# A change to a kernel

A Trainium2 kernel in Tile. Each change is traced through the code before it is run; then its result is given, and at the end why.

## The reference

~~~python
import numpy as np
def setup_inputs():
    batch, heads, seq, dim = (8, 12, 1024, 64)
    return {'Q': np.random.randn(batch, heads, seq, dim).astype(np.float32), 'K': np.random.randn(batch, heads, seq, dim).astype(np.float32), 'V': np.random.randn(batch, heads, seq, dim).astype(np.float32), 'stride': 64}
def reference(Q: np.ndarray, K: np.ndarray, V: np.ndarray, stride: int) -> np.ndarray:
    batch, heads, seq, dim = Q.shape
    scale = 1.0 / np.sqrt(dim)
    result = np.zeros_like(V)
    for i in range(seq):
        attend_positions = np.arange(0, seq, stride)
        q = Q[:, :, i:i + 1, :].copy()
        k = K[:, :, attend_positions, :].copy()
        v = V[:, :, attend_positions, :].copy()
        scores = np.einsum('bhqd,bhkd->bhqk', q, k) * scale
        weights = np.exp(scores - np.max(scores, axis=-1, keepdims=True))
        weights = weights / (np.sum(weights, axis=-1, keepdims=True) + 1e-10)
        result[:, :, i, :] = np.einsum('bhqk,bhkd->bhqd', weights, v)[:, :, 0, :]
    return result.astype(np.float32)
import numpy as _np_drawn
_drawn = setup_inputs
def setup_inputs():
    _np_drawn.random.seed(228257001)
    return _drawn()
~~~

## The kernel

This version passes the check below.

~~~python
import dataclasses
import math
from contextlib import ExitStack
import concourse.bass as bass
import concourse.tile as tile
from concourse import bass_utils, mybir
from concourse._compat import with_exitstack
FP32 = mybir.dt.float32
BF16 = mybir.dt.bfloat16
I16 = mybir.dt.int16
I32 = mybir.dt.int32
AF = mybir.ActivationFunctionType
ALU = mybir.AluOpType
def _ap_with(ap: bass.AP, new_ap, extra_offset: int = 0) -> bass.AP:
    return dataclasses.replace(
        ap, ap=[list(p) for p in new_ap], offset=ap.offset + extra_offset
    )
def _copy(nc, out: bass.AP, in_: bass.AP):
    sides = [
        mybir.BassSymbolicTensorAccessPattern(
            ap=side.ap, dtype=side.dtype, bass_ap=side,
            is_dma=True, for_custom_bir_dma=True,
        )
        for side in (in_, out)
    ]
    return nc.sync.add_instruction(
        mybir.InstDMACopy(
            name=nc.get_next_instruction_name(), engine=mybir.EngineType.SP,
            ins=sides[:1], outs=sides[1:], queue="qSPDynamicHW",
            mode="Copy",
        )
    )
class Program:
    ENGINES = ("PE", "DVE", "ACT", "POOL", "SP")
    def __init__(self, nc, tc):
        self.nc, self.tc, self.ops = nc, tc, []
        self.writer, self.readers = {}, {}
    def op(self, engine, fn, reads=(), writes=(), after=(), lane=None, gate=None, gates=()):
        i = len(self.ops)
        deps, own = set(after), set()
        for k in reads:
            deps.add(self.writer.get(k))
            own.add(self.writer.get(k))
        for k in writes:
            deps.update(self.readers.get(k, ()))
            deps.add(self.writer.get(k))
            own.add(self.writer.get(k))
        deps.discard(None)
        for k in reads:
            self.readers.setdefault(k, []).append(i)
        for k in writes:
            self.writer[k], self.readers[k] = i, []
        self.ops.append(dict(
            engine=engine, fn=fn, lane=lane or engine, deps=deps, own=own,
            gate=gate, gates=gates,
        ))
        return i
    def plan(self):
        known = {e: {} for e in self.ENGINES}
        before = {e: {} for e in self.ENGINES}
        signals = set()
        carriers = {}
        for i, o in enumerate(self.ops):
            if o["gate"]:
                carriers.setdefault(o["gate"], []).append(i)
        def learn(e, d):
            for k, v in self.ops[d]["done"].items():
                known[e][k] = max(known[e].get(k, -1), v)
        for i, o in enumerate(self.ops):
            e, waits = o["engine"], []
            if e == "PE":
                for gate, n in o["gates"]:
                    assert carriers[gate][n - 1] < i, (i, gate, n)
                    learn(e, carriers[gate][n - 1])
            for d in sorted(o["deps"], reverse=True):
                p = self.ops[d]
                if p["lane"] == e and (e == "PE" or d not in o["own"]):
                    continue
                if known[e].get(p["lane"], -1) >= d:
                    continue
                assert e != "PE", ("PE needs more gates", i, d, p["lane"])
                while self.ops[d]["gate"]:
                    assert any(self.ops[j]["lane"] == p["lane"] for j in range(d + 1, i)), (i, o, d, p)
                    d = next(j for j in range(d + 1, i) if self.ops[j]["lane"] == p["lane"])
                waits.append(d)
                learn(e, d)
            o["waits"] = waits
            signals.update(waits)
            done = dict(known[e])
            if o["lane"] == e:
                for k, v in before[e].items():
                    done[k] = max(done.get(k, -1), v)
                before[e] = done
            done[o["lane"]] = i
            o["done"] = done
        counts = {}
        for i, o in enumerate(self.ops):
            transfer = o["lane"] != o["engine"]
            o["step"] = 16 if transfer else int(i in signals or o["engine"] == "PE")
            if o["gate"]:
                assert not transfer and i not in signals
                o["step"] = 0
            if o["step"]:
                counts[o["lane"]] = counts.get(o["lane"], 0) + o["step"]
            o["count"] = counts.get(o["lane"], 0)
        return counts, list(carriers)
    def emit(self, pe):
        nc = self.nc
        engines = {
            "PE": nc.tensor, "DVE": nc.vector, "ACT": nc.scalar,
            "POOL": nc.gpsimd, "SP": nc.sync,
        }
        counts, names = self.plan()
        sems = {lane: self.tc.alloc_semaphore(f"at_{lane}") for lane in counts}
        gates = {name: self.tc.alloc_semaphore(f"gate_{name}") for name in names}
        with self.tc.tile_critical(no_gpsimd_drain=True):
            for o in self.ops:
                if o["engine"] == "PE":
                    continue
                for d in o["waits"]:
                    p = self.ops[d]
                    engines[o["engine"]].wait_ge(sems[p["lane"]], p["count"])
                r = o["fn"]()
                if o["gate"]:
                    r.then_inc(gates[o["gate"]], 1)
                elif o["step"]:
                    r.then_inc(sems[o["lane"]], o["step"])
            for lane, n in counts.items():
                if lane.startswith("out"):
                    nc.sync.wait_ge(sems[lane], n)
            pe(sems["PE"], gates)
@with_exitstack
def kernel_body(
    ctx: ExitStack,
    tc: tile.TileContext,
    Q: bass.AP,
    K: bass.AP,
    V: bass.AP,
    stride: int,
    out: bass.AP,
):
    nc = tc.nc
    B, H, S, D = Q.shape
    NK = S // stride
    scale = 1.0 / math.sqrt(D)
    P = 128
    HG = 4
    NG = B * H // HG
    NC = NG // 2
    SD = S * D
    KW = P + NK
    TURN = 4
    assert B * H == NG * HG and S == 1024 and D == 64 and NK == 16 and NG % TURN == 0
    QBUFS = 10
    OBUFS = 8
    sb = ctx.enter_context(tc.tile_pool(name="sb", bufs=1))
    ps = ctx.enter_context(tc.tile_pool(name="ps", bufs=1, space=bass.MemoryType.PSUM))
    edge = sb.tile([P, 32], FP32, name="edge")
    k_raw = sb.tile([P, NC, D], FP32, name="k_raw")
    v_raw = sb.tile([P, NC, D], FP32, name="v_raw")
    k_bf = sb.tile([P, NC, D], BF16, name="k_bf")
    identity = sb.tile([P, P], BF16, name="identity")
    qn = [sb.tile([P, 32 * D], FP32, name=f"qn{i}") for i in range(QBUFS)]
    qb = [sb.tile([P, 32 * D], BF16, name=f"qb{i}") for i in range(2)]
    out_sb = [sb.tile([P, 4, 8, D], FP32, name=f"out_sb{i}") for i in range(OBUFS)]
    qt = [sb.tile([P, 32 * D], BF16, name=f"qt{i}") for i in range(2)]
    rec = [sb.tile([P, 8, 4], FP32, name=f"rec{i}") for i in range(2)]
    w_all = sb.tile([P, 2, 8, P], BF16, name="w_all")
    v_all = sb.tile([P, 4, 4 * D + 4], BF16, name="v_all")
    w_bufs, v_bufs = [w_all[:, i] for i in range(2)], [v_all[:, i] for i in range(4)]
    k_t = sb.tile([P, NG + 1, 2, KW], BF16, name="k_t")
    k_r = sb.tile([P, NC, D], BF16, name="k_r")
    v_bf = sb.tile([P, NC, D], BF16, name="v_bf")
    v_rep = sb.tile([P, NC, 2, D], BF16, name="v_rep")
    perm_v = sb.tile([P, 2, 2, 2, 2, NK], BF16, name="perm_v")
    s_sel = sb.tile([P, 4], BF16, name="s_sel")
    mask = sb.tile([P, 4, D], BF16, name="mask")
    sc_ps = [ps.tile([P, 512], FP32, name=f"sc{i}") for i in range(2)]
    o_ps = [ps.tile([P, 3, 512], FP32, name=f"o{i}") for i in range(2)]
    prog = Program(nc, tc)
    op = prog.op
    stored = {}
    blocks = ((0, 3), (3, 2), (5, 3))
    def load(g):
        n = P if g < 2 else 32
        op("SP", lambda: _copy(
            nc, qn[g % QBUFS],
            _ap_with(Q, [[HG * SD // n, n], [1, HG * SD // n]], g * HG * SD),
        ), writes=[f"qn{g % QBUFS}{h}" for h in range(2)], lane=f"q{g % QBUFS}")
    kv_src = [[stride * D, P], [2 * HG * SD, NC], [1, D]]
    def load_rows(name, tile_, src):
        op("SP", lambda: nc.sync.dma_start(tile_, _ap_with(src, kv_src)),
           writes=[name], lane=name)
    load_rows("k_raw", k_raw, K)
    load(0)
    load_rows("v_raw", v_raw, V)
    for g in range(1, QBUFS):
        load(g)
    op("POOL", lambda: nc.gpsimd.memset(identity, 0.0), writes=["identity"])
    op("POOL", lambda: nc.gpsimd.affine_select(
        out=identity, in_=identity, compare_op=ALU.not_equal, fill=1.0, base=0,
        pattern=[[-1, P]], channel_multiplier=1,
    ), reads=["identity"], writes=["identity"])
    id_v = identity.rearrange("p (c b a k) -> p c b a k", c=2, b=2, a=2)
    for c in range(2):
        for a in range(2):
            op("POOL", lambda c=c, a=a: nc.gpsimd.tensor_copy(
                out=perm_v[:, c, a],
                in_=id_v[:, c, :, a].unsqueeze(2).to_broadcast([P, 2, 2, NK]),
            ), reads=["identity"], writes=[f"perm{c}{a}"])
    op("DVE", lambda: nc.vector.memset(k_t, 0.0),
       writes=[f"k_t{m}{c}{s}" for m in range(2) for c in range(2) for s in range(4)],
       gate="scaled")
    op("DVE", lambda: nc.vector.memset(w_all, 0.0),
       writes=[f"w{i}{a}" for i in range(2) for a in range(2)], gate="scaled")
    op("DVE", lambda: nc.vector.tensor_reduce(
        out=s_sel, in_=identity.rearrange("p (h s k) -> p s h k", h=2, s=4),
        op=ALU.max, axis=mybir.AxisListType.XY,
    ), reads=["identity"], writes=["s_sel"])
    op("POOL", lambda: nc.gpsimd.tensor_copy(
        out=v_all[:, :, 4 * D :], in_=s_sel.unsqueeze(1).to_broadcast([P, 4, 4])
    ), reads=["s_sel"], writes=["ones"])
    op("POOL", lambda: nc.gpsimd.tensor_copy(
        out=mask, in_=s_sel.unsqueeze(2).to_broadcast([P, 4, D])
    ), reads=["s_sel"], writes=["mask"])
    halves = (slice(0, 4), slice(4, NC))
    def key_rows(m):
        part = halves[m]
        op("ACT", lambda: nc.scalar.copy(k_bf[:, part], k_raw[:, part]),
           reads=["k_raw"], writes=[f"k_bf{m}"])
        op("DVE", lambda: nc.vector.transpose(
            k_r[:, part].rearrange("p n d -> p (n d)").bitcast(I32),
            k_bf[:, part].rearrange("p n d -> p (n d)").bitcast(I32),
        ), reads=[f"k_bf{m}"], writes=[f"k_r{m}"])
    def keys(m, c, s):
        part = halves[m]
        src, dst, col = 32 * (2 * c + s % 2), 32 * (2 * (s % 2) + s // 2), NK + 32 * s
        e, fn = ("POOL", nc.gpsimd.tensor_copy) if m == 0 and s >= 2 else ("ACT", nc.scalar.copy)
        op(e, lambda: fn(
            k_t[dst : dst + 32, 2 * part.start + c : 2 * part.stop : 2, :, col : col + NK],
            k_r[src : src + 32, part].rearrange(
                "p n (a k f) -> p a n f k", a=2, f=2
            )[:, s // 2],
        ), reads=[f"k_r{m}"] + ["mask", "turn"] * (e == "POOL"),
           writes=[f"k_t{m}{c}{s}"] + ["turn"] * (e == "POOL"), gate="copied" if (m, c, s) == (0, 1, 1) else None)
    def value_sums(n):
        rows = o_ps[n][:, 0:2, 0 : NC // 2 * D].rearrange("p c (n d) -> p c n d", d=D)
        for c in range(2):
            r = nc.tensor.matmul(
                rows[:, c], lhsT=perm_v[:, c].rearrange("p a b e k -> p (a b e k)"),
                rhs=v_bf[:, 6 * n : 6 * n + 6], start=True, stop=True,
            )
        return r
    def value_rows(n):
        op("PE", None, reads=["v_bf"] + [f"perm{c}{a}" for c in range(2) for a in range(2)],
           writes=[f"o{n}"], gates=[("value", 1)])
        rows = o_ps[n][:, 0:2, 0 : NC // 2 * D].rearrange("p c (n d) -> p c n d", d=D)
        op("DVE", lambda: nc.vector.tensor_copy(
            out=v_rep[:, 6 * n : 6 * n + 6].rearrange("p n c d -> p c n d"), in_=rows
        ), reads=[f"o{n}"], writes=[f"v_rep{n}"])
    def values(g):
        v = v_bufs[g % 4]
        op("POOL", lambda: nc.gpsimd.tensor_tensor(
            out=v[:, 0 : 4 * D].rearrange("p (s d) -> p s d", s=4), in0=mask,
            in1=v_rep[:, g // 2, g % 2].unsqueeze(1).to_broadcast([P, 4, D]),
            op=ALU.mult,
        ), reads=["mask", "v_rep0", "v_rep1"], writes=[f"v{g % 4}"], gate="masked")
    half = 16 * D
    def cast(g):
        q, b = qn[g % QBUFS], qb[g % 2]
        op("ACT", lambda: nc.scalar.copy(b[:, half:], q[:, half:]),
           reads=[f"qn{g % QBUFS}1"], writes=[f"qb{g % 2}1"])
        op("POOL", lambda: nc.gpsimd.tensor_copy(out=b[:, 0:half], in_=q[:, 0:half]),
           reads=[f"qn{g % QBUFS}0"] + [f"qb{g % 2}1"] * (g >= 3) + ["turn"] * (g < 2),
           writes=[f"qb{g % 2}0"] + ["turn"] * (g < 2))
    def transpose(g):
        k_in = {0: "00", 1: "01", 8: "10", 9: "11"}.get(g)
        op("DVE", lambda: nc.vector.transpose(qt[g % 2].bitcast(I32), qb[g % 2].bitcast(I32)),
           reads=[f"qb{g % 2}0", f"qb{g % 2}1"] + [f"k_t{k_in}{s}" for s in range(4) if k_in],
           writes=[f"qt{g % 2}"], gate="turned")
    def scores(g):
        s = g % 2
        op("PE", None,
           reads=[f"qt{g % 2}"] + [f"k_t{int(min(g, NG - 1) >= 8)}{g % 2}{i}" for i in range(4)],
           writes=[f"sc{s}0", f"sc{s}1"], gates=[("turned", g + 1)])
        if g == NG:
            return
        sc, w = sc_ps[s], w_bufs[g % 2]
        for a in range(2):
            wa = w[64 * a : 64 * a + 64]
            op("ACT", lambda a=a, wa=wa: nc.scalar.activation(
                out=_ap_with(wa, [wa.ap[0], [P, 8], [1, 2], [2, 32]], extra_offset=64 * a),
                in_=sc[64 * a : 64 * a + 64].rearrange("p (t x q) -> p t x q", t=8, x=2),
                func=AF.Exp, bias=0.0, scale=scale,
            ), reads=[f"sc{s}{a}"], writes=[f"w{g % 2}{a}"], gate="raised" if a else None,
               after=[stored[g - OBUFS]] if a and g >= OBUFS else [])
    def outputs(g, c):
        t = (3 * g + c) % 2
        o_buf, o_key, to_key = o_ps[t], f"o{t}", f"out{g % OBUFS}{c}"
        i0, n = blocks[c]
        op("PE", None, reads=[f"w{g % 2}0", f"w{g % 2}1", f"v{g % 4}", "ones"], writes=[o_key],
           gates=[
               [("raised", g + 1), ("masked", g + 1), ("scaled", 2 * g + 2)],
               [("copied", g + 1)], [("scaled", 2 * g + 3)],
           ][c])
        slot = out_sb[g % OBUFS]
        r = rec[g % 2][:, i0 : i0 + n]
        o = o_buf[:, 0:n, 0 : 4 * D].rearrange("p i (s d) -> p i s d", s=4)
        to = slot[:, :, i0 : i0 + n].rearrange("p s i d -> p i s d")
        by = r.unsqueeze(3).to_broadcast([P, n, 4, D])
        r_key = f"rec{g % 2}{c}"
        sums = op("DVE", lambda: nc.vector.reciprocal(r, o_buf[:, 0:n, 4 * D : 4 * D + 4]),
                  reads=[o_key], writes=[r_key])
        if c < 2:
            op("DVE", lambda: nc.vector.tensor_tensor(out=to, in0=o, in1=by, op=ALU.mult),
               reads=[o_key, r_key], writes=[to_key], gate="scaled")
        else:
            op("ACT", lambda: nc.scalar.copy(to, o), reads=[o_key], writes=[to_key, f"copy{g}"],
               after=[sums])
            op("POOL", lambda: nc.gpsimd.tensor_tensor(out=to, in0=to, in1=by, op=ALU.mult),
               reads=[to_key, r_key], writes=[to_key])
    def store(g):
        o = out_sb[g % OBUFS]
        stored[g] = op("SP", lambda: _copy(
            nc,
            _ap_with(out, [[16 * D, P], [2 * SD, 2], [1, 16 * D]], g * HG * SD),
            _ap_with(o, [o.ap[0], [1, 1], [1, 32 * D]]),
        ), reads=[f"out{g % OBUFS}{c}" for c in range(3)], lane=f"out{g % OBUFS}")
    key_rows(0)
    for s in range(4):
        keys(0, 0, s)
    cast(0)
    transpose(0)
    for s in range(4):
        keys(0, 1, s)
    scores(0)
    cast(1)
    op("POOL", lambda: nc.gpsimd.tensor_copy(out=v_bf, in_=v_raw), reads=["v_raw"],
       writes=["v_bf"], gate="value")
    value_rows(0)
    transpose(1)
    value_rows(1)
    values(0)
    values(1)
    cast(2)
    for g in range(NG):
        if g + 2 < NG:
            transpose(g + 2)
        if g + 3 < NG:
            cast(g + 3)
        if g + 2 < NG:
            values(g + 2)
        scores(g + 1)
        for c in range(3):
            outputs(g, c)
        if g == 1:
            key_rows(1)
        if 2 <= g < 6:
            for i in range(2 * g - 4, 2 * g - 2):
                keys(1, i // 4, i % 4)
        op("ACT", lambda: nc.scalar.nop(), reads=[f"copy{g}"], gate="copied")
        if g == NG - 2:
            op("DVE", lambda: nc.vector.nop(), gate="turned")
        store(g)
        if g + QBUFS < NG:
            load(g + QBUFS)
    def pe_stream(done, gates):
        pe = nc.tensor
        def score_products(g, k):
            for e in range(2):
                for f in range(2):
                    r = pe.matmul(
                        sc_ps[g % 2], lhsT=k_t[:, k, f, NK * (1 - e) : NK * (1 - e) + P],
                        rhs=_ap_with(
                            qt[g % 2], [qt[g % 2].ap[0], [D, 8], [16 * D, 2], [2, 32]],
                            extra_offset=8 * D * e + f,
                        ),
                        start=e + f == 0, stop=e + f == 2,
                    )
            r.then_inc(done, 1)
        pe.wait_ge(gates["turned"], 1)
        score_products(0, 0)
        pe.wait_ge(gates["value"], 1)
        for n in range(2):
            value_sums(n).then_inc(done, 1)
        with pe.Fori(0, NG // TURN) as turn:
            for j in range(TURN):
                pe.wait_ge(gates["turned"], j + 2)
                score_products(j + 1, turn * TURN + (j + 1))
                for c, (i0, n) in enumerate(blocks):
                    if c == 0:
                        pe.wait_ge(gates["raised"], j + 1)
                        pe.wait_ge(gates["masked"], j + 1)
                    if c == 1:
                        pe.wait_ge(gates["copied"], j + 1)
                    else:
                        pe.wait_ge(gates["scaled"], 2 * j + 2 + c // 2)
                    for i in range(n):
                        r = pe.matmul(
                            o_ps[(3 * j + c) % 2][:, i, 0 : 4 * D + 4],
                            lhsT=w_bufs[j % 2][:, i0 + i], rhs=v_bufs[j % 4],
                            start=True, stop=True,
                        )
                    r.then_inc(done, 1)
            for name, n in (("turned", 1), ("raised", 1), ("masked", 1), ("scaled", 2), ("copied", 1)):
                pe.sem_inc(gates[name], -n * TURN)
    prog.emit(pe_stream)
_INS = ['Q', 'K', 'V', 'stride']
_OUTS = [((8, 12, 1024, 64), 'float32')]
_NUMBERS = {'stride': 64}
def kernel(**inputs):
    import numpy as _np
    import concourse.bacc as _bacc
    import concourse.tile as _tile
    from concourse import mybir as _mybir
    from concourse.bass_utils import run_bass_kernel_spmd as _run
    nc = _bacc.Bacc("TRN2", target_bir_lowering=False, num_devices=1)
    arrays, args = {}, []
    for name in _INS:
        if name in _NUMBERS:
            args.append(_NUMBERS[name])
            continue
        a = _np.ascontiguousarray(inputs[name])
        if a.dtype.kind in "iu":
            a = a.astype(_np.int64)
        arrays[f"in_{name}_dram"] = a
        args.append(nc.dram_tensor(f"in_{name}_dram", a.shape, _mybir.dt.from_np(a.dtype), kind="ExternalInput").ap())
    for i, (shape, dtype) in enumerate(_OUTS):
        dt = _mybir.dt.from_np(_np.dtype(dtype))
        args.append(nc.dram_tensor(f"out_{i}_dram", shape, dt, kind="ExternalOutput").ap())
    with _tile.TileContext(nc) as tc:
        kernel_body(tc, *args)
    r = _run(nc, [arrays], core_ids=[0])
    got = tuple(r.results[0][f"out_{i}_dram"] for i in range(len(_OUTS)))
    return got[0]
~~~

## The check

Each version is built for the chip and then run in the instruction-level simulator with its race detector on. The run must end, and the outputs must be finite and agree with the reference within bounds. A version can fail by a data race, a semaphore race, a deadlock, NaN or inf, wrong values, a read of memory that it has not written, or a refusal by the build. The simulator fills memory that was never written with NaN and refuses most reads of bytes that still belong to an earlier tile. Tile gives a tile its slot at its first write; tiles of one tag take their slots in the order in which the code first writes them, while other ready work may be reordered; a deadlock over slots is found when the kernel is built. The race detector takes semaphore waits and drains, with what follows from them, as order. Queue order serves between TensorE's matmuls and transposes, except in the row-tile case below; on another engine it does not order a compute instruction's write after an earlier compute instruction's read, whatever the distance. It also counts as data races, when nothing orders them, two engines on one PSUM bank and 32-partition quadrant, reads included; two matmuls from different row tiles of one tiling mode into one bank and quadrant; and two Pool instructions in which different Q7 cores both read or both write the same 16 partitions, the cores being counted from each operand's start partition. A wait on an engine's compute instruction covers its earlier compute instructions. Most reads of SBUF or PSUM bytes last written under another tensor's name are refused, padding included.

## Change 1, to the kernel above

~~~diff
--- before.py
+++ after.py
@@ -35,7 +35,7 @@
     def __init__(self, nc, tc):
         self.nc, self.tc, self.ops = nc, tc, []
         self.writer, self.readers = {}, {}
-    def op(self, engine, fn, reads=(), writes=(), after=(), lane=None, gate=None, gates=()):
+    def op(self, engine, fn, reads=(), writes=(), after=(), lane=None, gate=None, gates=(), last=False):
         i = len(self.ops)
         deps, own = set(after), set()
         for k in reads:
@@ -52,7 +52,7 @@
             self.writer[k], self.readers[k] = i, []
         self.ops.append(dict(
             engine=engine, fn=fn, lane=lane or engine, deps=deps, own=own,
-            gate=gate, gates=gates,
+            gate=gate, gates=gates, last=last,
         ))
         return i
     def plan(self):
@@ -96,7 +96,7 @@
         counts = {}
         for i, o in enumerate(self.ops):
             transfer = o["lane"] != o["engine"]
-            o["step"] = 16 if transfer else int(i in signals or o["engine"] == "PE")
+            o["step"] = 16 if transfer else int(i in signals or o["engine"] == "PE" or o["last"])
             if o["gate"]:
                 assert not transfer and i not in signals
                 o["step"] = 0
@@ -125,10 +125,9 @@
                     r.then_inc(gates[o["gate"]], 1)
                 elif o["step"]:
                     r.then_inc(sems[o["lane"]], o["step"])
-            for lane, n in counts.items():
-                if lane.startswith("out"):
-                    nc.sync.wait_ge(sems[lane], n)
+            nc.sync.wait_ge(sems["POOL"], counts["POOL"])
             pe(sems["PE"], gates)
+        return [(sems[lane], n) for lane, n in counts.items() if lane.startswith("out")]
 @with_exitstack
 def kernel_body(
     ctx: ExitStack,
@@ -153,6 +152,7 @@
     assert B * H == NG * HG and S == 1024 and D == 64 and NK == 16 and NG % TURN == 0
     QBUFS = 10
     OBUFS = 8
+    LAST = 2
     sb = ctx.enter_context(tc.tile_pool(name="sb", bufs=1))
     ps = ctx.enter_context(tc.tile_pool(name="ps", bufs=1, space=bass.MemoryType.PSUM))
     edge = sb.tile([P, 32], FP32, name="edge")
@@ -318,14 +318,16 @@
             op("ACT", lambda: nc.scalar.copy(to, o), reads=[o_key], writes=[to_key, f"copy{g}"],
                after=[sums])
             op("POOL", lambda: nc.gpsimd.tensor_tensor(out=to, in0=to, in1=by, op=ALU.mult),
-               reads=[to_key, r_key], writes=[to_key])
-    def store(g):
+               reads=[to_key, r_key], writes=[to_key], last=g == NG - 1)
+    def send(g):
         o = out_sb[g % OBUFS]
-        stored[g] = op("SP", lambda: _copy(
+        return _copy(
             nc,
             _ap_with(out, [[16 * D, P], [2 * SD, 2], [1, 16 * D]], g * HG * SD),
             _ap_with(o, [o.ap[0], [1, 1], [1, 32 * D]]),
-        ), reads=[f"out{g % OBUFS}{c}" for c in range(3)], lane=f"out{g % OBUFS}")
+        )
+    def store(g):
+        stored[g] = op("SP", lambda: send(g), reads=[f"out{g % OBUFS}{c}" for c in range(3)], lane=f"out{g % OBUFS}")
     key_rows(0)
     for s in range(4):
         keys(0, 0, s)
@@ -361,7 +363,8 @@
         op("ACT", lambda: nc.scalar.nop(), reads=[f"copy{g}"], gate="copied")
         if g == NG - 2:
             op("DVE", lambda: nc.vector.nop(), gate="turned")
-        store(g)
+        if g < NG - LAST:
+            store(g)
         if g + QBUFS < NG:
             load(g + QBUFS)
     def pe_stream(done, gates):
@@ -404,7 +407,13 @@
                     r.then_inc(done, 1)
             for name, n in (("turned", 1), ("raised", 1), ("masked", 1), ("scaled", 2), ("copied", 1)):
                 pe.sem_inc(gates[name], -n * TURN)
-    prog.emit(pe_stream)
+    pending = prog.emit(pe_stream)
+    early = send(NG - 2)
+    with tc.tile_critical(sync_engine=mybir.EngineType.SP, no_gpsimd_drain=True) as landed:
+        for sem, n in pending:
+            nc.sync.wait_ge(sem, n)
+    tc.declare_no_dep(landed, early.ins, reason="waits for older stores alone")
+    send(NG - 1)
 _INS = ['Q', 'K', 'V', 'stride']
 _OUTS = [((8, 12, 1024, 64), 'float32')]
 _NUMBERS = {'stride': 64}
~~~

### Trace

1. The diff, hunk by hunk.
 - `op(...)` gains `last=False`, stored in the op record.
 - `plan` gives step 1 to an op with `o["last"]`.
 - `emit` drops the SP waits on every `out*` lane from the critical section, adds `nc.sync.wait_ge(sems["POOL"], counts["POOL"])`, and returns the `out*` semaphores with their counts.
 - `LAST = 2` is added.
 - The c=2 Pool multiply gets `last=g == NG - 1`. The store body moves to `send(g)`, and `store` wraps it.
 - `store(g)` runs only for g < 22, since NG = 96/4 = 24.
 - After `emit`: `send(22)`, a second critical section on SP waiting on the returned pairs, a `declare_no_dep`, then `send(23)`.

2. Plan bookkeeping. Does `last` clash with a gate? The assertion `assert not transfer and i not in signals` sits under `if o["gate"]`, and the Pool multiply has no gate, so its step is 1. Is it the last counted Pool op? After `outputs(23, 2)` the code adds only the ACT nop for that trip. `values`, another late Pool op, is guarded by `g + 2 < NG` and is gated anyway. So `counts["POOL"]` is reached exactly when the g=23 multiply increments, and the wait can be met and cannot be met early. It closes on the counting loop.

3. Which Pool signals vanish? In the old code `store(22)` waited on Pool's g=22 multiply, so that multiply counted. Now nothing names it, and its step is 0. Does another op wait on it? `rec0` slot c=2 would next be rewritten at g=24, which does not exist, and `out6` at g=30, which does not exist either. Counts are derived after `signals` is filled, so every other wait uses consistent numbers. At g=23 the c=2 reciprocal waits for the readers of `rec12`, the Pool multiply of g=21, which is still in `signals`. This closes.

4. Reuse of `out_sb`. `stored[g - OBUFS]` at g=23 reads `stored[15]`, and at g=22 `stored[14]`. Stores exist for 0..21, so no key is missing. At g=8 the ACT exponent with a=1 waits for `stored[0]`, as before. The `load` after `store` needs g + 10 < 24, so g at most 13; no load stands near the removed stores. `lambda: send(g)` binds the `g` of `store`'s own call, so each store has its right group.

5. Does the one Pool wait order everything that `send(22)` and `send(23)` read? Slot 23 % 8 = 7 is written by DVE at c=0 and c=1, by ACT's copy at c=2, and by Pool's in-place multiply at c=2.
 The Pool multiply depends on `to_key` (ACT copy) and `r_key` (DVE reciprocal). `sorted(..., reverse=True)` takes the copy first; Pool cannot know that copy, so it waits for it. The copy has `after=[sums]`, and the PE op ahead of it precedes the reciprocal, so ACT cannot already know `sums` and waits for DVE. The c=0 and c=1 multiplies are earlier DVE instructions than that reciprocal, and a wait on an engine's compute instruction covers its earlier compute instructions. Pool → ACT → DVE therefore covers all three parts.
 For slot 22 % 8 = 6, Pool's g=22 multiply is earlier on Pool, ACT's copy earlier on ACT and the DVE writes earlier on DVE. They are covered by the same wait. SP issues both sends after that wait, so the reads have real order with the writers.

6. Slots 6 and 7 also have older stores in flight (g=14 and g=15). Those are reads of `out_sb`, and their reuse by g=22 and g=23 was ordered through `stored[14]` and `stored[15]`. Reading again beside a read is no conflict.

7. DRAM side. Group g covers elements from g × 4 × 65536 = g × 262144. The pattern spans 128 × 1024 = 131072, twice at step 131072, hence exactly 262144. Groups 22 and 23 are disjoint from each other and from all earlier stores, so DMAs in flight together do not touch the same bytes. The Trainium skill's DMA page says two DMAs through one queue are not ordered; here none is needed.

8. Completion of the older stores. Lanes `out0`..`out5` carry g = k, k+8, k+16, so 48 each; `out6` carries 6 and 14, `out7` 7 and 15, so 32 each. The second critical section waits for these totals on SP. Within a lane, can a later store's partial increments satisfy it? The total is the full sum, so it means all landed, in agreement with the skill's DMA page about needing the full count. Intermediate lane waits are unaltered.

9. Completion of stores 22 and 23. They are issued outside any critical section, so Tile tracks them, supplies their semaphores and drains at the tail. They carry no `then_inc` on the `out` lanes, and the totals in step 8 do not include them, so no increments are mixed.

10. Could the second critical section hang by standing ahead of the first on SP? It needs increments from DMAs issued in the first, which is written earlier and is atomic for scheduling; ordering is by priority and the first is ready from the start. `declare_no_dep(landed, early.ins, ...)` lifts only the tie to `early`. If `early` or `send(23)` fell on the other side of the waits, both orders still finish, since neither feeds an `out` lane. How the builder treats this call and a raw `InstDMACopy` outside a critical section is not in the printed lines; the objects used (`add_instruction`'s result, which also takes `then_inc`) are plausible.

11. PE stream. `pe(sems["PE"], gates)` still follows in program text but on PE's own queue. The SP wait depends on Pool, which depends on PE's loop; PE waits for no SP wait at the end, so no cycle forms. The engines' ends: DVE's g=23 work and ACT's nop do not wait on the removed stores.

12. Weighing. The riskiest new access is the DMA read of `out_sb[7]` by `send(23)`, closed by `nc.sync.wait_ge(sems["POOL"], counts["POOL"])` with the `after=[sums]` chain. No data, semaphore or value fault was found; what remains is builder behaviour around the two tracked DMAs. The forecast is that it passes.

Verdict before the run: it passes the check (chance of passing: 80 in 100).

### Result

The version passed the check. It also gave the right result on a Trainium2 chip.

## Why change 1 passed

A near version failed with a data race:

~~~text
RaceCondition: Single-core race (core 0)
READ(out_sb6_84) without proper synchronization with prior op WRITE(out_sb6_84) which is Pool instruction #89, but this READ is only synchronized with Pool instructions through #88. The current op is SDMA packets on HWDGE queue of SP (qSPDynamicHW) engines 0,1,2,3,4,5,6,7,8,9,10,11,12,13,14,15 (#48 on engine 0).
Prior Instruction I-855 :  PL TensorTensor wait:S[at_ACT]>=49 out=[dt.float32@out_sb6_84_set+320:[[2048, 128], [64, 3], [512, 4], [1, 64]]] in=[dt.float32@out_sb6_84_set+320:[[2048, 128], [64, 3], [512, 4], [1, 64]], dt.float32@rec0_88_set+20:[[32, 128], [1, 12], [0, 64]]] op=AluOpType.mult 
[cut]
~~~

From that version to this one (the hunks that bear on the fault; 3 others are left out):

~~~diff
--- before.py
+++ after.py
@@ -97,5 +97,5 @@
         for i, o in enumerate(self.ops):
             transfer = o["lane"] != o["engine"]
-            o["step"] = 16 if transfer else int(i in signals or o["engine"] == "PE")
+            o["step"] = 16 if transfer else int(i in signals or o["engine"] == "PE" or o["last"])
             if o["gate"]:
                 assert not transfer and i not in signals
@@ -126,4 +126,5 @@
                 elif o["step"]:
                     r.then_inc(sems[o["lane"]], o["step"])
+            nc.sync.wait_ge(sems["POOL"], counts["POOL"])
             pe(sems["PE"], gates)
         return [(sems[lane], n) for lane, n in counts.items() if lane.startswith("out")]
@@ -318,5 +319,5 @@
                after=[sums])
             op("POOL", lambda: nc.gpsimd.tensor_tensor(out=to, in0=to, in1=by, op=ALU.mult),
-               reads=[to_key, r_key], writes=[to_key])
+               reads=[to_key, r_key], writes=[to_key], last=g == NG - 1)
     def send(g):
         o = out_sb[g % OBUFS]
~~~

The riskiest access is the DMA read of the last two `out_sb` slots, since `send(22)` and `send(23)` stand outside the planned program and no `store` op waits for their writers. `nc.sync.wait_ge(sems["POOL"], counts["POOL"])` orders them. Its target includes the group 23 multiply because `last=g == NG - 1` and `or o["last"]` give that multiply a counted step. Code and check together decide it: a wait on an engine's compute instruction covers its earlier compute instructions. The group 22 multiply, uncounted because no op names it, is therefore covered too, and ACT's copy and DVE's parts follow through the Pool multiply's wait and `after=[sums]`.

The near version lacked these lines. Its message names the pair: a DMA on SP's queue reads `out_sb6_84`, and I-855, a Pool TensorTensor, writes it. Slot 6 is group 22, and offset 320 = 5 × 64 is the c = 2 block. I-855's `wait:S[at_ACT]>=49` is its wait for the copy. The read was ordered only through Pool #88, likely the group 21 multiply, which `store(21)` had waited for; I-855 is #89.

The trace in hindsight. The forecast was right. Step 5 decided it, with step 2 showing that the target includes the last multiply and step 3 that the group 22 multiply counts nothing; the near message, which finds no order past #88, agrees with step 3. "In flight" in step 6 is loose: the exponents of groups 22 and 23 wait for `stored[14]` and `stored[15]`, so those stores had landed before their slots were rewritten. Recounted: 22 stores, lane totals 48 and 32, 262144 elements per group. Step 10 rested on a guess about `declare_no_dep`, scheduling of the critical sections and raw DMA outside one, and step 9 on Tile's tracking of the sends. The pass, also on a chip, settles that this build accepts them and that the run ends.

To carry over. When stores move out of a hand-planned semaphore program, check that the last writer, or a later compute instruction on its engine, still increments a counted semaphore and that the issuing queue waits for it, or that a drain covers the writer, and that the writers on other engines are covered too, by that instruction's own waits or by other waits or drains, since dropping the planned reader can also drop that writer's signal.
